# A change to a kernel

A Trainium2 kernel in Tile for eight cores. Each change is traced through the code before it is run; then its result is given, and at the end why.

## The inputs

From the reference program:

~~~python
D_MODEL = 1024
BATCH = 1
SEQ = 256
DEPTH = 2
DEC_BATCH = 1
DEC_SEQ = 256
PAST_LEN = 128
BRANCH_WIDTH = 512
N_BRANCHES = 5
DIFF_HEADS = 4
DIFF_HEAD_DIM = 64
DIFF_V_DIM = 128
PARTIAL_ROPE_DIM = DIFF_HEAD_DIM // 4
ROPE_THETA = 500000.0
SC_KERNEL = 3
CONF_KERNEL = 31
MLA_HEADS = 4
MLA_NOPE = 64
MLA_ROPE = 32
MLA_V = 128
MLA_Q_RANK = 256
MLA_KV_RANK = 128
MLA_ROPE_THETA = 10000.0
MEM_HEADS = 4
MEM_HEAD_DIM = 128
N_MEM = 256
Q_BLOCK = 128
EPS = 1e-6
IN_SPLITS = (
    DIFF_HEADS * 2 * DIFF_HEAD_DIM, DIFF_HEADS * 2 * DIFF_HEAD_DIM, DIFF_HEADS * DIFF_V_DIM, BRANCH_WIDTH,
    BRANCH_WIDTH, BRANCH_WIDTH, BRANCH_WIDTH, BRANCH_WIDTH,
    2 * BRANCH_WIDTH, BRANCH_WIDTH,
    MLA_Q_RANK, MLA_KV_RANK, MLA_ROPE, BRANCH_WIDTH,
    MEM_HEADS * MEM_HEAD_DIM, BRANCH_WIDTH,
    N_BRANCHES * D_MODEL,
)
IN_COLS = sum(IN_SPLITS)
kernel_name = "hybrid_parallel_gated_encoder"
_drawn_inputs = setup_float32
def setup_float32(seed: int = 0) -> dict:
    key = jax.random.key(0)
    ks = jax.random.split(key, 32)
    f32 = jnp.float32
    n = lambda k, shape, s=1.0: (jax.random.normal(k, shape, f32) * s)
    gain = lambda k, shape: 1.0 + 0.02 * jax.random.normal(k, shape, f32)
    return {
        "x_prompt": n(ks[0], (BATCH, SEQ, D_MODEL)),
        "x_sample": n(ks[1], (DEC_BATCH, DEC_SEQ, D_MODEL)),
        "mem_prompt": n(ks[2], (BATCH, N_MEM, D_MODEL)),
        "mem_sample": n(ks[3], (DEC_BATCH, N_MEM, D_MODEL)),
        "norm_pre": gain(ks[4], (DEPTH, D_MODEL)),
        "w_in": n(ks[5], (DEPTH, D_MODEL, IN_COLS), D_MODEL ** -0.5),
        "diff_lambda": n(ks[6], (DEPTH, 4, DIFF_HEAD_DIM), 0.1),
        "diff_subln": gain(ks[7], (DEPTH, DIFF_V_DIM)),
        "sconv_w": n(ks[8], (DEPTH, SC_KERNEL, BRANCH_WIDTH), SC_KERNEL ** -0.5),
        "conf_dw_w": n(ks[9], (DEPTH, CONF_KERNEL, BRANCH_WIDTH), CONF_KERNEL ** -0.5),
        "conf_dw_b": n(ks[10], (DEPTH, BRANCH_WIDTH), 0.02),
        "conf_ln_g": gain(ks[11], (DEPTH, BRANCH_WIDTH)),
        "conf_ln_b": n(ks[12], (DEPTH, BRANCH_WIDTH), 0.02),
        "mla_q_norm": gain(ks[13], (DEPTH, MLA_Q_RANK)),
        "mla_w_uq": n(ks[14], (DEPTH, MLA_Q_RANK, MLA_HEADS * (MLA_NOPE + MLA_ROPE)), MLA_Q_RANK ** -0.5),
        "mla_kv_norm": gain(ks[15], (DEPTH, MLA_KV_RANK)),
        "mla_w_ukv": n(ks[16], (DEPTH, MLA_KV_RANK, MLA_HEADS * (MLA_NOPE + MLA_V)), MLA_KV_RANK ** -0.5),
        "mem_norm": gain(ks[17], (DEPTH, D_MODEL)),
        "mem_w_kv": n(ks[18], (DEPTH, D_MODEL, 2 * MEM_HEADS * MEM_HEAD_DIM), D_MODEL ** -0.5),
        "w_branch": n(ks[19], (DEPTH, N_BRANCHES, BRANCH_WIDTH, D_MODEL), BRANCH_WIDTH ** -0.5),
        "w_out": n(ks[20], (DEPTH, D_MODEL, D_MODEL), D_MODEL ** -0.5),
        "norm_post": gain(ks[21], (DEPTH, D_MODEL)),
    }
def setup_float32(seed=0):
    import zlib
    import numpy as np
    out = dict(_drawn_inputs(seed))
    spreads = {}
    factors = {'diff_subln': 11.534,
     'conf_dw_b': 2.847,
     'conf_ln_g': 14.619,
     'conf_ln_b': 30.85,
     'mla_q_norm': 8.0,
     'mla_kv_norm': 8.0,
     'mem_norm': 8.0}
    for name, (base, spread) in spreads.items():
        noise = np.random.default_rng([zlib.crc32(name.encode()), seed]).standard_normal(out[name].shape)
        drawn = base * np.exp(spread * noise) if base else spread * noise
        out[name] = __import__('jax').numpy.asarray(drawn.astype(out[name].dtype))
    for name, factor in factors.items():
        out[name] = (out[name] * factor).astype(out[name].dtype)
    return out
def setup_inputs():
    return {k: jnp.asarray(v).astype(jnp.bfloat16) for k, v in setup_float32(0).items()}
~~~

## The kernel

This version passes the check below. Parts that the changes do not touch are left out, as marked.

~~~python
import math
from contextlib import ExitStack
import numpy as np
import concourse.bass as bass
from concourse import mybir
from concourse.kernels.custom_comms.operand import DstId, remote_transfer
from concourse.kernels.custom_comms.subchip_allgather import plan
from concourse.libnrt import PhysicalAddress, get_dma_mask_from_physical, logical_to_physical_core_id
BF = mybir.dt.bfloat16
HF = mybir.dt.float16
F32 = mybir.dt.float32
AF = mybir.ActivationFunctionType
ALU = mybir.AluOpType
AX = mybir.AxisListType
P = 128
T = 256
D = 1024
EPS = 1e-6
GROUP = [list(range(8))]
(A_Q, A_K, A_V, A_Z, B_B, B_C, B_X, B_Z, C_A, C_B, C_Z, D_CQ, D_CKV, D_KR, D_Z, E_Q, E_Z, GATES) = (
    0, 512, 1024, 1536, 2048, 2560, 3072, 3584, 4096, 4608, 5120, 5632, 5888, 6016, 6048, 6560, 7072, 7584)
def input_shard_spec():
    return {}
def _rope_consts():
    pos = np.arange(T, dtype=np.float32)
    def tab(rd, theta):
        inv = np.float32(theta) ** (-(np.arange(0, rd, 2, dtype=np.float32) / rd))
        ang = pos[:, None] * inv[None, :]
        return np.cos(ang).T, np.sin(ang).T
    def fill(cm, sm, r, base, rd, theta):
        c, s = tab(rd, theta)
        h = rd // 2
        for d in range(h):
            cm[base + d] = c[d]
            cm[base + h + d] = c[d]
            sm[base + d] = s[d]
            sm[base + h + d] = s[d]
            r[base + d, base + h + d] = -1.0
            r[base + h + d, base + d] = 1.0
# ... lines 40 to 44 left out
    eye = np.eye(P, dtype=np.float32)
    gsum = (np.arange(P)[:, None] % 32 == np.arange(P)[None, :] % 32).astype(np.float32) / D
    return (np.concatenate([eye, gsum], axis=1).astype(np.float16),
            np.concatenate([rd_.T, rm.T, cd, sd, cm, sm], axis=1).astype(np.float16))
def kernel(tc, ins, outs):
    with ExitStack() as es:
        kernel = _Kernel(tc, ins, outs, es)
        with tc.manual_schedule():
            kernel.run()
class _Kernel:
    DOUBLE = ("ga", "gb", "bc", "bx")
    def __init__(self, tc, ins, outs, es):
        self.tc, self.ins, self.outs, self.nc = tc, ins, outs, tc.nc
# ... lines 58 to 63 left out
        self.wk = es.enter_context(tc.sbuf_pool(name="wk", bufs=2))
# ... lines 65 to 73 left out
    def load_x(self, pre):
        x = self.cst.tile([P, 2, 2, T], BF, name=f"own_{pre}")
        for t in range(2):
            for j, n in enumerate(("prompt", "sample")):
                src = self.ins[f"{pre}_{n}"][0].rearrange("(t r i) c -> t r i c", t=2, r=4)[t][bass.ds(self.q, 1)]
                self.nc.sync.dma_start(out=x[:, j, t, :], in_=src.rearrange("o i (g c) -> (o g) i c", g=4))
        return x
    def mine(self, x):
        return x[:, bass.ds(self.st, 1), :, :].rearrange("p a t c -> p (a t) c")
    def load_gain(self):
        self.rows = self.cst.tile([64, 2, P], BF, name="rows")
        self.nc.sync.dma_start(out=self.rows[0:8], in_=self.ins["norm_pre"].rearrange("l (k c) -> k l c", c=P))
    def load_first(self):
        ins, rows = self.ins, self.rows
        qs = bass.ds(self.q * P, P)
        for out, src in ((rows[8:39], ins["conf_dw_w"].rearrange("l k c -> k l c")[:, :, qs]),
                         (rows[39:42], ins["sconv_w"].rearrange("l k c -> k l c")[:, :, qs]),
                         (rows[42:44], ins["mla_q_norm"].rearrange("l (k c) -> k l c", c=P)),
                         (rows[44:45], ins["mla_kv_norm"].rearrange("l (o c) -> o l c", o=1))):
            self.nc.sync.dma_start(out=out, in_=src)
    def small_loads(self):
        ins, cst = self.ins, self.cst
        qs = bass.ds(self.q * P, P)
        one = lambda ap: ap.rearrange("l (o c) -> o l c", o=1)
        self.rowz = cst.tile([4, 2, P], BF, name="rowz")
        self.gp = cst.tile([P, 2, T], BF, name="gp")
        self.dl = cst.tile([P, 2, 4 * 64], BF, name="dl")
# ... lines 101 to 110 left out
        for g in range(4):
            todo.append((self.gp[32 * g:32 * g + 32], ins["norm_post"][:, g * T:(g + 1) * T].partition_broadcast(32)))
        for out, src in todo:
            yield self.nc.sync.dma_start(out=out, in_=src)
    def hold(self, ap):
        n = self.nheld = getattr(self, "nheld", -1) + 1
        if n == 0:
            self.token = self.cst.tile([1, 128], BF, name="token")
        self.nc.sync.dma_start(out=self.token[0:1, n:n + 1], in_=ap if ap.dtype == BF else ap.bitcast(BF))
    def prep_gain(self, li):
        nc = self.nc
        ps = self.pt.tile([P, 8, P], BF, name="tr")
        nc.tensor.transpose(ps[:, 0, 0:8], self.rows[0:8, li, :], self.identb[0:8, 0:8])
        g = self.cst.tile([P, 8], F32, name=f"gn{li}")
        nc.vector.tensor_copy(g[:], ps[:, 0, 0:8])
        self.S[li]["gn"] = g
    def wload(self, li, key, src, shape, cols):
        t = self.w1.tile(shape, BF, name=f"w{key}", bufs=2 if key in self.DOUBLE else 1)
        self.W[li][key] = t
        self.paced(t, src.rearrange("(k p) c -> p k c", p=P)[:, :, cols])
    def paced(self, t, src):
        if t.shape[1] < 4 and t.shape[2] < T:
            self.nc.sync.dma_start(out=t[:], in_=src)
            return
        big = t.shape[1] == 8 or not self.skipped
        self.skipped = not big
        if big and len(self.flight) >= 3:
            self.hold(self.flight[-3][0:1, 0, 0:1])
        self.nc.sync.dma_start(out=t[:], in_=src)
        self.flight.append(t)
        next(self.smalls, None)
    def load_win(self, li, *names):
        cols = dict(ga=C_A, gb=C_B, bc=B_C, bx=B_X, aq=A_Q, ak=A_K, av=A_V, bb=B_B, bz=B_Z, eq=E_Q, cz=C_Z, az=A_Z, dz=D_Z, ez=E_Z)
        for n in names:
            self.wload(li, n, self.ins["w_in"][li], [P, 8, P], bass.ds(self.q * P + cols[n], P))
    def load_latent(self, li):
        self.wload(li, "cq", self.ins["w_in"][li], [P, 8, 416], slice(D_CQ, D_CQ + 416))
    def load_heads(self, li):
        self.wload(li, "uq", self.ins["mla_w_uq"][li], [P, 2, 96], bass.ds(self.q * 96, 96))
        self.wload(li, "ukv", self.ins["mla_w_ukv"][li], [P, 1, 192], bass.ds(self.q * 192, 192))
    def load_mem_w(self, li):
        for key, c in (("mk", 0), ("mv", 512)):
            self.wload(li, key, self.ins["mem_w_kv"][li], [P, 8, P], bass.ds(self.q * P + c, P))
    def load_gates(self, li, *which):
        for i in which:
            self.wload(li, f"g{i}", self.ins["w_in"][li], [P, 8, T], bass.ds(self.q * T + GATES + i * D, T))
    def load_late(self, li):
        self.load_gates(li, 4, 1, 0, 3, 2)
        for i in (1, 0, 3, 2, 4):
            self.wload(li, f"b{i}", self.ins["w_branch"][li][i], [P, 4, T], bass.ds(self.q * T, T))
        t = self.w1.tile([P, 2, D], BF, name="wo")
        self.W[li]["o"] = t
        self.paced(t, self.ins["w_out"][li][bass.ds(self.q * T, T), :].rearrange("(m p) c -> p m c", p=P))
    def rsqrt(self, out, ss, scale):
        nc, (n, m) = self.nc, out.shape
        v = self.sm.tile([P, m], F32, name=f"rv{m}")
        if scale == 1.0:
            nc.vector.tensor_scalar(out=v[0:n], in0=ss, scalar1=EPS, scalar2=None, op0=ALU.add)
        else:
            nc.vector.tensor_scalar(out=v[0:n], in0=ss, scalar1=scale, scalar2=EPS, op0=ALU.mult, op1=ALU.add)
        nc.gpsimd.tensor_tensor(out=out, in0=v[0:n], in1=self.mhalf[0:n, 0:m], op=ALU.pow)
    def row_ss(self, xs, scale):
        nc, n = self.nc, len(xs)
        ss = self.sm.tile([P, n], F32, name=f"rowss{n}")
        for t, x in enumerate(xs):
            jk = self.wk.tile([P, T], BF, name="rowjk", tag="junk")
            if t == 1:
                nc.vector.scalar_tensor_tensor(out=jk[:], in0=x, scalar=scale * scale, in1=x, op0=ALU.mult, op1=ALU.mult,
                                               accum_out=ss[:, t:t + 1])
                continue
            nc.scalar.activation(out=jk[:], in_=x, func=AF.Square, scale=scale, accum_out=ss[:, t:t + 1])
        return ss
    def row_r(self, ss):
        nc, n = self.nc, ss.shape[1]
        st = self.pt.tile([P, 512], F32, name="st", tag="tr")
        nc.tensor.matmul(st[:, 0:n], lhsT=self.gsum[:], rhs=ss[:], start=True, stop=True)
        r = self.sm.tile([P, n], F32, name=f"rowr{n}", bufs=3)
        self.rsqrt(r[:], st[:, 0:n], 1.0)
        return r
    def row_rms(self, xs, scale):
        return self.row_r(self.row_ss(xs, scale))
    def rows_hb(self, x, r):
        hb = self.wk.tile([P, T], HF, name="hb")
        self.nc.vector.tensor_scalar(out=hb[:], in0=x, scalar1=r, scalar2=None, op0=ALU.mult)
        return hb
    def rows_T(self, hb, pairs):
        nc = self.nc
        ps = self.pt.tile([P, 8, P], HF, name="tr")
        for j in range(2):
            nc.tensor.transpose(ps[:, j, :], hb[:, j * P:(j + 1) * P], self.ident)
        for dst, gain in pairs:
            nc.vector.tensor_tensor(out=dst.rearrange("p (g j) i -> p j g i", j=2),
                                    in0=ps[:, 0:2, :].rearrange("p j (g i) -> p j g i", g=4),
                                    in1=gain.rearrange("p (g j) -> p j g", j=2).unsqueeze(3).to_broadcast([P, 2, 4, 32]), op=ALU.mult)
    def prep_first(self, li):
        nc, cst, sl = self.nc, self.cst, self.S[li]
        ps = self.pt.tile([P, 8, P], BF, name="tr")
        nc.tensor.transpose(ps[:, 0, 0:45], self.rows[0:45, li, :], self.identb[0:45, 0:45])
        cv = cst.tile([P, 45], F32, name=f"cv{li}")
        nc.vector.tensor_copy(cv[:], ps[:, 0, 0:45])
        cvd = cst.tile([P, 34], BF, name=f"cvd{li}")
        nc.vector.tensor_scalar_mul(cvd[:, 0:31], cv[:, 8:39], 0.5)
        nc.vector.tensor_copy(cvd[:, 31:34], cv[:, 39:42])
        cvf = cst.tile([P, 34], F32, name=f"cvf{li}")
        nc.vector.tensor_copy(cvf[:], cvd[:])
        sl.update(gl=cv[:, 42:45], dg=cst.tile([P, 34, P], BF, name="dg", bufs=1), cvd=cvd, cvf=cvf)
    def prep_small(self, li):
        nc, cst, sl = self.nc, self.cst, self.S[li]
        ps = self.pt.tile([P, 8, P], BF, name="tr")
        nc.tensor.transpose(ps[:, 0, 0:4], self.rowz[:, li, :], self.identb[0:4, 0:4])
        lam0 = 0.8 - 0.6 * math.exp(-0.3 * li)
        dv = cst.tile([P, 4], F32, name=f"dv{li}")
        nc.vector.tensor_scalar_mul(dv[:, 0:1], ps[:, 0, 3:4], (1.0 - lam0) * 0.5)
        nc.vector.tensor_scalar_mul(dv[:, 1:3], ps[:, 0, 1:3], 0.5)
        nc.vector.tensor_copy(dv[:, 3:4], ps[:, 0, 0:1])
        sl.update(dv=dv)
    def prep_post(self):
        for li in range(2):
            gph = self.cst.tile([P, T], BF, name=f"gph{li}")
            self.nc.vector.tensor_scalar_mul(gph[:], self.gp[:, li, :], 0.5)
            self.S[li]["gph"] = gph
    def diag_act(self, li, a, b):
        sl = self.S[li]
        for j in range(a, b):
            self.nc.scalar.activation(out=sl["dg"][:, j, :], in_=self.identb, func=AF.Copy, scale=sl["cvf"][:, j:j + 1])
    def diag(self, li, a, b, eng=None):
        sl = self.S[li]
        (eng or self.nc.gpsimd).tensor_tensor(out=sl["dg"][:, a:b, :], in0=self.identb.unsqueeze(1).to_broadcast([P, b - a, P]),
                                              in1=sl["cvd"][:, a:b].unsqueeze(2).to_broadcast([P, b - a, P]), op=ALU.mult)
    def prep_lam(self, li):
        nc, sm, sl = self.nc, self.sm, self.S[li]
        lam0 = 0.8 - 0.6 * math.exp(-0.3 * li)
        dl = self.dl[:, li, :].rearrange("p (a b) -> p a b", a=4)
        j = sm.tile([P, 64], F32, name="dlj")
        acc = sm.tile([P, 2], F32, name="dla")
        for a in range(2):
            nc.vector.scalar_tensor_tensor(out=j[:], in0=dl[:, 2 * a], scalar=1.0, in1=dl[:, 2 * a + 1],
                                           op0=ALU.mult, op1=ALU.mult, accum_out=acc[:, a:a + 1])
        ex = sm.tile([P, 2], F32, name="dle")
        nc.scalar.activation(out=ex[:], in_=acc[:], func=AF.Exp)
        lam = self.cst.tile([P, 1], F32, name=f"lam{li}")
        nc.vector.tensor_sub(lam[:], ex[:, 0:1], ex[:, 1:2])
        nc.vector.tensor_scalar_add(lam[:], lam[:], lam0)
        sl["lam"] = lam
    def proj(self, w, rhs, o):
        for k in range(8):
            self.nc.tensor.matmul(o, lhsT=w[:, k, :], rhs=rhs(k), start=(k == 0), stop=(k == 7))
    def projT(self, w, rhs):
        ps = self.pp.tile([P, 512], F32, name="pj")
        o = ps[:, 0:T]
        self.proj(w, rhs, o)
        return o
    def tokmajor(self, lhs, rhs_of_k, nk, name):
        nc = self.nc
        ps = self.pp.tile([P, 512], F32, name="pj")
        for t in range(2):
            for k in range(nk):
                nc.tensor.matmul(ps[:, t * P:(t + 1) * P], lhsT=lhs(k, t), rhs=rhs_of_k(k), start=(k == 0), stop=(k == nk - 1))
        v = self.wk.tile([P, 2, P], HF, name=name, bufs=1)
        nc.scalar.copy(out=v[:].rearrange("p a b -> p (a b)"), in_=ps[:, 0:2 * P])
        return v
    def rope_mm(self, raw, n, rot):
        rp = self.pa.tile([P, 2, T], F32, name="at")
        self.nc.tensor.matmul(rp[0:n].rearrange("p a b -> p (a b)"), lhsT=rot[0:n, 0:n],
                              rhs=raw[0:n].rearrange("p a b -> p (a b)"), start=True, stop=True)
        return rp
    def rope_dve(self, raw, rp, n, cos, sin):
        nc = self.nc
        o = self.wk.tile([P, 2, T], HF, name="qk", bufs=1)
        t1 = self.wk.tile([P, 2, T], HF, name="qkt", bufs=1)
        bc = lambda tab: tab[0:n].unsqueeze(1).to_broadcast([n, 2, T])
        nc.vector.tensor_tensor(out=o[0:n], in0=raw[0:n], in1=bc(cos), op=ALU.mult)
        nc.vector.tensor_tensor(out=t1[0:n], in0=rp[0:n], in1=bc(sin), op=ALU.mult)
        nc.vector.tensor_tensor(out=o[0:n], in0=o[0:n], in1=t1[0:n], op=ALU.add)
        return o
    def recip(self, ssum):
        r = self.sm.tile([P, 2], F32, name="rs", bufs=4)
        self.nc.vector.reciprocal(r[:], ssum[:])
        return r
    def normed(self, p, r):
        pn = self.wk.tile([P, 2, T], HF, name="pn")
        for t in range(2):
            self.nc.vector.tensor_scalar(out=pn[:, t, :], in0=p[:, t, :], scalar1=r[:, t:t + 1], scalar2=None, op0=ALU.mult)
        return pn
    def scores(self, qT, kT, scale):
        nc = self.nc
        sp = self.pa.tile([P, 2, T], F32, name="at")
        for t in range(2):
            nc.tensor.matmul(sp[:, t, :], lhsT=qT[:, t * P:(t + 1) * P], rhs=kT, start=True, stop=True)
        m = self.sm.tile([P, 2], F32, name="m")
        nc.vector.reduce_max(m[:], sp[:], axis=AX.X)
        nm = self.sm.tile([P, 2], F32, name="nm")
        nc.vector.tensor_scalar_mul(nm[:], m[:], -scale)
        p = self.wk.tile([P, 2, T], HF, name="p", bufs=3)
        ssum = self.sm.tile([P, 2], F32, name="ssum", bufs=4)
        for t in range(2):
            nc.scalar.activation(out=p[:, t, :], in_=sp[:, t, :], func=AF.Exp, bias=nm[:, t:t + 1], scale=scale,
                                 accum_out=ssum[:, t:t + 1])
        return p, ssum
    def transp(self, a):
        nc = self.nc
        ps = self.pt.tile([P, 8, P], HF, name="tr")
        for t in range(2):
            for kt in range(2):
                nc.tensor.transpose(ps[:, kt * 2 + t, :], a[:, t, kt * P:(kt + 1) * P], self.ident)
        o = self.wk.tile([P, 2, T], HF, name="aT")
        nc.scalar.copy(out=o[:].rearrange("p a b -> p (a b)"), in_=ps[:, 0:4, :].rearrange("p a b -> p (a b)"))
        return o
    def silu2(self, li, name, hT):
        return self.silu2_tail(name, self.projT(self.W[li][name], hT))
    def silu2_tail(self, name, ps):
        nc = self.nc
        th = self.wk.tile([P, T], BF, name="th")
        nc.scalar.activation(out=th[:], in_=ps, func=AF.Tanh, scale=0.5)
        o = self.wk.tile([P, T], BF, name=f"s2{name}", bufs=1)
        nc.vector.scalar_tensor_tensor(out=o[:], in0=th[:], scalar=1.0, in1=ps, op0=ALU.add, op1=ALU.mult)
        return o
    def to(self, phys):
        pa = PhysicalAddress.from_phys(phys)
        return [DstId(rid=pa.rid, pnc=pa.pnc)]
    def sent(self, src):
        self.unread.append(src)
        return self.done
    def settle(self):
        if self.unread:
            self.cc.wait_inc(self.done, 16 * len(self.unread), acquire_for_writing=self.unread, block_collective=True)
        self.unread = []
    def send4(self, cc, slot, dst, src, sem):
        done = self.sent(src)
        for arm in self.tc.SwitchCoreId([mybir.EngineType.Pool], n=128):
            me = plan(4, arm.node_id_4 & 1)[arm.pa.phys]
            cc.remote_dma_fused([remote_transfer(dst_ids=self.to(w.dst), dma_engine_mask=w.engines, remote_sem=sem.sem,
                                                 src=src, dst=slot(me.rank)) for w in me.writes], local_sem=done)
        cc.wait_inc(sem, 16, acquire=[dst], expected_ns=2200)
    def scatter4(self, cc, dst, src, sem):
        for arm in self.tc.SwitchCoreId([mybir.EngineType.Pool], n=128):
# ... lines 347 to 349 left out
            for w in me.writes:
                rd = pl[w.dst].rank
                engines = [e for e in range(16) if w.engines >> e & 1]
                for g in range(4):
                    transfers.append(remote_transfer(
                        dst_ids=self.to(w.dst), dma_engine_mask=1 << engines[g], remote_sem=sem.sem,
                        src=src[32 * rd:32 * rd + 32, g * T:(g + 1) * T], dst=dst[32 * g:32 * g + 32, me.rank, :]))
            cc.remote_dma_fused(transfers)
        cc.wait_inc(sem, 16, acquire=[dst], expected_ns=2200)
    def send_rank0(self, cc, dst, src, sem):
        for arm in self.tc.SwitchCoreId([mybir.EngineType.Pool], n=128):
            r8 = arm.logical % 8
            p0 = logical_to_physical_core_id(arm.logical - r8, arm.node_id_4 & 1, trn_type="TRN2")
            mask = get_dma_mask_from_physical(arm.pa.phys, p0)
            engines = [e for e in range(16) if mask >> e & 1][:8]
            st, r = r8 // 4, r8 % 4
            cc.remote_dma_fused([remote_transfer(
                dst_ids=self.to(p0), dma_engine_mask=(1 << engines[2 * g]) | (1 << engines[2 * g + 1]), remote_sem=sem.sem,
                src=src[32 * g:32 * g + 32, :], dst=dst[32 * r:32 * r + 32, st, g * T:(g + 1) * T]) for g in range(4)])
            if r8 == 0:
                cc.wait_inc(sem, 64, acquire=[dst], expected_ns=2200)
    def run(self):
        nc, tc, cst, ev = self.nc, self.tc, self.cst, self.ev
        c1, c2 = _rope_consts()
        self.evf = [ev.tile([P, 2, D], BF, name=f"evf{t}") for t in range(2)]
        self.mhalf = cst.tile([P, 8], F32, name="mhalf")
        nc.vector.memset(self.mhalf[:], -0.5)
        self.ones = cst.tile([P, 1], BF, name="ones")
# ... lines 378 to 380 left out
        idn = cst.tile([P, 2 * P], HF, name="idn")
        nc.scalar.dma_start(out=idn[:], in_=nc.inline_tensor(c1, name="kident")[:])
        self.ident = idn[:, 0:P]
        warm = cst.tile([P, 1], F32, name="warm")
# ... lines 385 to 388 left out
        table = cst.tile([P, 2 * P + 4 * T], HF, name="table")
# ... lines 390 to 396 left out
        self.mrows = cst.tile([8, 2, P], BF, name="mrows")
        self.nc.sync.dma_start(out=self.mrows[:], in_=self.ins["mem_norm"].rearrange("l (k c) -> k l c", c=P))
        idb = cst.tile([P, P], BF, name="identb")
        nc.vector.tensor_copy(idb[:], self.ident)
        self.identb = idb[:]
        self.gsum = cst.tile([P, P], F32, name="gsum")
        nc.vector.tensor_copy(self.gsum[:], idn[:, P:2 * P])
        self.evh = ev.tile([P, 8, 8, 32], HF, name="evh")
        self.evm = [ev.tile([P, 8, 8, 32], HF, name=f"evm{li}") for li in range(2)]
        self.evc = ev.tile([P, 4, 4, 2, 32], HF, name="evlat")
        self.evs = ev.tile([P, 4, 4], F32, name="evs")
        self.evx = [ev.tile([P, 4, T], BF, name=f"ev{n}") for n in "abcde"]
        self.evz = [ev.tile([P, 4, T], BF, name=f"evz{t}") for t in range(2)]
        shared = [e[:] for e in [self.evh, *self.evm, self.evc, self.evs, *self.evx, *self.evz, *self.evf]]
        with tc.collective(replica_groups=GROUP, shared_outs=shared, sems=28) as cc:
            self.cc, self.sem, self.unread = cc, iter(cc.sems), []
            self.done = next(self.sem)
            self.hs = cst.tile([P, 2, 8, 32], HF, name="hs")
# ... lines 415 to 417 left out
            self.prep_gain(0)
            r = self.row_r(ss)
            hb = [self.rows_hb(self.x[t], r[:, t:t + 1]) for t in range(2)]
            for t in range(2):
                self.rows_T(hb[t], [(self.hs[:, t], self.S[0]["gn"][:])])
            self.send_rows(self.evh, self.hs)
            self.hold(self.hs[0:1, 1, 7, 31:32])
            self.smalls = self.small_loads()
            self.load_win(0, "ga", "bc", "bx", "aq", "ak")
            self.ownm = self.load_x("mem")
            nc.sync.dma_start(out=table[:], in_=nc.inline_tensor(c2, name="ktable")[:])
            self.load_win(0, "av")
# ... lines 430 to 437 left out
        for t in range(2):
            for s in range(2):
                nc.sync.dma_start(out=self.outs[s][0, t * P:(t + 1) * P, :], in_=self.evf[t][:, s, :])
    def send_rows(self, dst, src):
        cc, sem, done = self.cc, next(self.sem), self.sent(src[:])
        for arm in self.tc.SwitchCoreId([mybir.EngineType.Pool], n=128):
            me = plan(4, arm.node_id_4 & 1)[arm.pa.phys]
            transfers = []
            for w in me.writes:
                engines = [e for e in range(16) if w.engines >> e & 1]
                for t in range(2):
                    transfers.append(remote_transfer(
                        dst_ids=self.to(w.dst), dma_engine_mask=(1 << engines[2 * t]) | (1 << engines[2 * t + 1]), remote_sem=sem.sem,
                        src=src[:, t].rearrange("p k i -> p (k i)"), dst=dst[:, 4 * t + me.rank].rearrange("p k i -> p (k i)")))
            cc.remote_dma_fused(transfers, local_sem=done)
        cc.wait_inc(sem, 16, acquire=[dst[:]], expected_ns=2600)
    def H(self, t=None):
        a, b = (0, 8) if t is None else (4 * t, 4 * t + 4)
        return lambda k: self.evh[:, a:b, k, :]
    def contiguous(self, src, name):
        c = self.wk.tile([P, 8, 2, P], HF, name=name, bufs=1)
        for t in range(2):
            self.nc.vector.tensor_copy(c[:, :, t, :].rearrange("p k (r i) -> p k r i", r=4),
                                       src[:, 4 * t:4 * t + 4].rearrange("p r k i -> p k r i"))
        return c
    def mem_ss(self):
        x = self.mine(self.ownm)
        ss = self.sm.tile([P, 2], F32, name="memss")
        jk = self.wk.tile([P, T], BF, name="rowjk", tag="junk")
        for t in range(2):
            self.nc.scalar.activation(out=jk[:], in_=x[:, t, :], func=AF.Square, accum_out=ss[:, t:t + 1])
        return x, ss
    def mem_gain(self):
        nc, gm = self.nc, []
        for li in range(2):
            ps = self.pt.tile([P, 8, P], BF, name="tr")
            nc.tensor.transpose(ps[:, 0, 0:8], self.mrows[:, li, :], self.identb[0:8, 0:8])
            gm.append(self.cst.tile([P, 8], F32, name=f"gm{li}"))
            nc.vector.tensor_copy(gm[li][:], ps[:, 0, 0:8])
        return gm
    def mem_b(self, x, gm, r):
        self.ms = [self.wk.tile([P, 2, 8, 32], HF, name=f"ms{li}", bufs=1) for li in range(2)]
        hb = [self.rows_hb(x[:, t, :], r[:, t:t + 1]) for t in range(2)]
        for t in range(2):
            self.rows_T(hb[t], [(self.ms[li][:, t], gm[li][:]) for li in range(2)])
        self.send_rows(self.evm[0], self.ms[0])
    def mem_k(self, li):
        mc = self.contiguous(self.evm[li], "tokc")
        kep = self.projT(self.W[li]["mk"], lambda k: self.evm[li][:, :, k, :])
        ke = self.wk.tile([P, T], HF, name="ke", bufs=1)
        self.nc.scalar.copy(out=ke[:], in_=kep)
        return mc, ke
    def mem_v(self, li, mc):
        return self.tokmajor(lambda k, t: mc[:, k, t, :], lambda k: self.W[li]["mv"][:, k, :], 8, "ve")
    def mem_kv(self, li):
        mc, ke = self.mem_k(li)
        return ke, self.mem_v(li, mc)
    def latent_mm(self, li, ps, t, a=0, b=8):
        for k in range(a, b):
            self.nc.tensor.matmul(ps[32 * t:32 * t + 32, 0:416], lhsT=self.hs[:, t, k, :], rhs=self.W[li]["cq"][:, k, :],
                                  start=(k == 0), stop=(k == 7))
    def latent_a(self, li, ps):
        nc, wk, sm, gl = self.nc, self.wk, self.sm, self.S[li]["gl"]
        jk = wk.tile([P, 384], BF, name="jk", tag="junk")
        ss = sm.tile([P, 2], F32, name="ss2")
# ... lines 503 to 505 left out
        r = sm.tile([P, 2], F32, name="r2")
        self.rsqrt(r[0:64], ss[0:64], 1.0)
        c = wk.tile([P, 416], HF, name="cn", bufs=1)
        nc.scalar.copy(out=c[0:64, 384:416], in_=ps[0:64, 384:416])
        nc.vector.tensor_scalar(out=c[0:64, 0:256], in0=ps[0:64, 0:256], scalar1=r[0:64, 0:1], scalar2=None, op0=ALU.mult)
        nc.vector.tensor_scalar(out=c[0:64, 256:384], in0=ps[0:64, 256:384], scalar1=r[0:64, 1:2], scalar2=None, op0=ALU.mult)
        return c
    def latent_b(self, li, c):
        nc, wk, gl = self.nc, self.wk, self.S[li]["gl"]
        tp = self.pt.tile([P, 8, P], HF, name="tr")
# ... lines 516 to 518 left out
        cs = wk.tile([P, 4, 64], HF, name="cs", bufs=1)
# ... lines 520 to 525 left out
    def lat(self, s, n=P):
        return self.evc[0:n, :, s, :, :].rearrange("p r t i -> p t r i")
    def out_rows(self, li, t, yb):
        nc, w = self.nc, self.W[li]
        zb = self.wk.tile([P, D], BF, name="zb", bufs=1)
        for h in range(2):
            zp = self.pp.tile([P, 512], F32, name="pj")
            for m in range(2):
                nc.tensor.matmul(zp[:], lhsT=yb[:, m * P:(m + 1) * P], rhs=w["o"][:, m, h * 512:(h + 1) * 512],
                                 start=(m == 0), stop=(m == 1))
            (nc.scalar.copy if h == 0 else nc.vector.tensor_copy)(out=zb[:, h * 512:(h + 1) * 512], in_=zp[:])
        return zb
    def post_a1(self, li, t):
        sp = self.pa.tile([P, 512], F32, name="sp", tag="at")
        for r in range(4):
            self.nc.tensor.matmul(sp[:, 0:T], lhsT=self.identb, rhs=self.evz[t][:, r, :], start=(r == 0), stop=(r == 3))
        ss = self.row_ss([sp[:, 0:T]], 0.5)
        sg = self.wk.tile([P, T], F32, name="sg", tag="yt")
        self.nc.vector.tensor_tensor(out=sg[:], in0=sp[:, 0:T], in1=self.S[li]["gph"][:], op=ALU.mult)
        self.sg = sg, ss
    def post_a2(self, li, t):
        nc, wk = self.nc, self.wk
        sg, ss = self.sg
        rz = self.row_r(ss)
        if li == 1:
            o = wk.tile([P, T], BF, name="fin")
        else:
            o = self.cst.tile([P, T], F32, name=f"x1_{t}")
        nc.vector.scalar_tensor_tensor(out=o[:], in0=sg[:], scalar=rz[:], in1=self.x[t], op0=ALU.mult, op1=ALU.add)
        if li == 1:
            self.send_rank0(self.cc, self.evf[t][:], o, next(self.sem))
        self.x[t] = o[:]
    def post_ss(self, t):
        self.ssn = self.row_ss([self.x[t]], 1.0)
    def post_a3(self):
        self.rnext = self.row_r(self.ssn)
    def post_b(self, t):
        self.rows_T(self.rows_hb(self.x[t], self.rnext[:]), [(self.hs[:, t], self.S[1]["gn"][:])])
        view = self.evh[:].rearrange("p a k i -> p a (k i)")
        self.send4(self.cc, lambda r: view[:, 4 * t + r, :], self.evh[:, 4 * t:4 * t + 4],
                   self.hs[:, t].rearrange("p k i -> p (k i)"), next(self.sem))
    def layer(self, li):
        nc, tc, wk, sm, cc = self.nc, self.tc, self.wk, self.sm, self.cc
        w, sl = self.W[li], self.S[li]
        evs, evx = self.evs, self.evx
        H = self.H()
        v32 = lambda ap: ap.rearrange("p (t r i) -> p t r i", t=2, r=4)
        names = (("gb", "ga"), ("bc", "bx"), ("aq", "ak"))
        pairs = [None] * 3
        def pair(n, t=None, js=(0, 1)):
            if pairs[n] is None:
                pairs[n] = self.pp.tile([P, 2, T], F32, name="pr", tag="pj")
            for j in js:
                o = pairs[n][:, j, :] if t is None else pairs[n][:, j, t * P:(t + 1) * P]
                self.proj(w[names[n][j]], self.H(t), o)
        hc = wk.tile([P, 8, 2, P], HF, name="tokc", bufs=1)
        def hcopy(t):
            nc.vector.tensor_copy(hc[:, :, t, :].rearrange("p k (r i) -> p k r i", r=4),
                                  self.evh[:, 4 * t:4 * t + 4].rearrange("p r k i -> p k r i"))
        def va_mm(ps, t):
            for k in range(8):
                nc.tensor.matmul(ps[:, t * P:(t + 1) * P], lhsT=hc[:, k, t, :], rhs=w["av"][:, k, :], start=(k == 0), stop=(k == 7))
        def va_out(ps):
            va = wk.tile([P, 2, P], HF, name="va", bufs=1)
            nc.scalar.copy(out=va[:].rearrange("p a b -> p (a b)"), in_=ps[:, 0:T])
            return va
        cin = wk.tile([P, T + 30], HF, name="cin", bufs=1)
        bin_ = wk.tile([P, T + 2], BF, name="bin", bufs=1)
        raw = wk.tile([P, 2, T], HF, name="raw")
        def pair_c():
            gb, ga = pairs[0][:, 0, :], pairs[0][:, 1, :]
            th = wk.tile([P, T], BF, name="th")
            nc.scalar.activation(out=th[:], in_=gb, func=AF.Tanh, scale=0.5)
            nc.vector.scalar_tensor_tensor(out=cin[:, 15:15 + T], in0=th[:], scalar=1.0, in1=ga, op0=ALU.add, op1=ALU.mult)
        def pair_b():
            bcs = wk.tile([P, T], BF, name="bcs", bufs=1)
            nc.scalar.copy(out=bcs[:], in_=pairs[1][:, 0, :])
            nc.vector.tensor_tensor(out=bin_[:, 1:1 + T], in0=bcs[:], in1=pairs[1][:, 1, :], op=ALU.mult)
        def pads():
            nc.vector.memset(cin[:, 0:15], 0.0)
            nc.vector.memset(cin[:, T + 15:T + 30], 0.0)
            nc.vector.memset(bin_[:, 0:1], 0.0)
            nc.vector.memset(bin_[:, T + 1:T + 2], 0.0)
        order = ((1, 0), (3, 2), (4,))
        tg, ysum = {}, {}
        def gates(t, group, pool=None):
            ps = (pool or self.pp).tile([P, 512], F32, name="gt", tag="at" if pool else "pj")
# ... lines 613 to 619 left out
            g = wk.tile([P, n], BF, name=f"tg{group}")
            nc.scalar.activation(out=g[:], in_=ps[:, 0:n], func=AF.Tanh, scale=0.5)
            if group == 0:
                nc.vector.tensor_scalar(out=g[:], in0=g[:], scalar1=1.0, scalar2=None, op0=ALU.add)
            tg[t, group] = g
        def branch(t, group):
            ps = self.pp.tile([P, 512], F32, name="pj")
# ... lines 627 to 633 left out
            if group == 0:
                bs = wk.tile([P, 2 * T], BF, name="bs", bufs=1)
                nc.scalar.copy(out=bs[:], in_=ps[:])
                pr = wk.tile([P, 2 * T], BF, name="prod", bufs=1)
                nc.gpsimd.tensor_tensor(out=pr[:], in0=bs[:], in1=g[:], op=ALU.mult)
                ysum[t] = wk.tile([P, T], F32, name="ysum")
                nc.gpsimd.tensor_tensor(out=ysum[t][:], in0=pr[:, 0:T], in1=pr[:, T:2 * T], op=ALU.add)
            elif group == 1:
                yt = wk.tile([P, 2 * T], F32, name="yt2", bufs=1)
                nc.vector.scalar_tensor_tensor(out=yt[:], in0=g[:], scalar=1.0, in1=ps[:], op0=ALU.add, op1=ALU.mult)
                ysum[t, 1] = wk.tile([P, T], F32, name="ysum1", bufs=1)
                nc.vector.tensor_tensor(out=ysum[t, 1][:], in0=yt[:, 0:T], in1=yt[:, T:2 * T], op=ALU.add)
                nc.vector.tensor_tensor(out=ysum[t][:], in0=ysum[t][:], in1=ysum[t, 1][:], op=ALU.add)
            else:
                yt = wk.tile([P, T], F32, name="yt")
                nc.vector.scalar_tensor_tensor(out=yt[:], in0=g[:], scalar=1.0, in1=ps[:, 0:T], op0=ALU.add, op1=ALU.mult)
                yb = wk.tile([P, T], BF, name="yb")
                nc.vector.tensor_tensor(out=yb[:], in0=ysum[t][:], in1=yt[:], op=ALU.add)
                return yb
        def conv(js, start=False, stop=False):
            for j in js:
                nc.tensor.matmul(ups[:, 0:T], lhsT=sl["dg"][:, j, :], rhs=cin[:, j:j + T], start=start and j == js[0],
                                 stop=stop and j == js[-1])
        lps = self.po.tile([P, 512], F32, name="po")
        if li == 0:
            hsc = wk.tile([P, 8, 2, 32], HF, name="hsc", bufs=1)
            for t in range(2):
                nc.scalar.copy(out=hsc[:, :, t, :], in_=self.hs[:, t])
            for k in range(8):
                nc.tensor.matmul(lps[0:64, 0:416], lhsT=hsc[:, k].rearrange("p t i -> p (t i)"), rhs=w["cq"][:, k, :],
                                 start=(k == 0), stop=(k == 7))
            self.prep_first(0)
            self.diag(0, 0, 8)
            self.diag(0, 15, 23, nc.vector)
            self.diag(0, 23, 31, nc.vector)
            lat = self.latent_a(li, lps)
            self.diag(0, 8, 15)
            pads()
            pair(0)
            pair_c()
            pair(1, js=(0,))
            self.latent_b(li, lat)
            self.diag(0, 31, 34)
            ups = self.po.tile([P, 512], F32, name="po")
            conv(range(15, 31), start=True)
            pair(1, js=(1,))
            pair(2)
            nc.scalar.copy(out=raw[:], in_=pairs[2][:])
            pair_b()
            conv(range(5))
            rp = self.rope_mm(raw, P, self.rotd)
            qk = self.rope_dve(raw, rp, P, self.cosd, self.sind)
            hcopy(0)
            hcopy(1)
            memx, mss = self.mem_ss()
            conv(range(5, 15), stop=True)
        else:
            self.post_a1(0, 1)
            self.latent_mm(li, lps, 0, 0, 3)
            pads()
            self.post_a2(0, 1)
            self.latent_mm(li, lps, 0, 3, 8)
            self.post_ss(1)
            pair(0, 0)
            self.post_a3()
            pair(1, 0)
            self.post_b(1)
            self.hold(self.hs[0:1, 1, 7, 31:32])
            self.flight = []
            self.load_heads(1)
            self.load_win(1, "bz", "bb", "az", "dz", "eq", "ez", "cz")
            self.load_late(1)
            pair(2, 0)
            hcopy(0)
            vps = self.pa.tile([P, 512], F32, name="vps", tag="at")
            va_mm(vps, 0)
# ... lines 710 to 713 left out
            ups = self.po.tile([P, 512], F32, name="po")
            pair(1, 1)
            self.latent_b(li, lat)
            pair_b()
            pair(2, 1)
            nc.scalar.copy(out=raw[:], in_=pairs[2][:])
            hcopy(1)
            conv(range(8), start=True)
            va_mm(vps, 1)
            rp = self.rope_mm(raw, P, self.rotd)
            va = va_out(vps)
        if li == 1:
            qk = self.rope_dve(raw, rp, P, self.cosd, self.sind)
            conv(range(8, 31), stop=True)
        u = wk.tile([P, T], HF, name="u", bufs=1)
        u2 = wk.tile([P, T], BF, name="u2", bufs=1)
        pr = [self.scores(qk[c * 64:(c + 1) * 64, 0, :], qk[c * 64:(c + 1) * 64, 1, :], 0.125) for c in range(2)]
        if li == 0:
            vps = self.pp.tile([P, 512], F32, name="pj")
            va_mm(vps, 0)
            va_mm(vps, 1)
            va = va_out(vps)
            self.prep_small(0)
            self.prep_lam(0)
        dv, lam = sl["dv"], sl["lam"]
        nc.vector.tensor_scalar_add(u[:], ups[:, 0:T], dv[:, 3:4])
        nc.vector.tensor_tensor(out=u2[:], in0=u[:], in1=u[:], op=ALU.mult)
        bz = self.silu2(li, "bz", H)
        bb = self.projT(w["bb"], H)
        if li == 0:
            mem = memx, self.mem_gain(), self.row_r(mss)
        stp = self.pt.tile([P, 512], F32, name="stp", tag="tr")
        for t in range(2):
            nc.tensor.matmul(stp[:, t:t + 1], lhsT=u[:, t * P:(t + 1) * P], rhs=self.ones[:], start=True, stop=True)
            nc.tensor.matmul(stp[:, 2 + t:3 + t], lhsT=u2[:, t * P:(t + 1) * P], rhs=self.ones[:], start=True, stop=True)
        sb_ps = self.po.tile([P, 512], F32, name="po")
        for j in range(3):
            nc.tensor.matmul(sb_ps[:, 0:T], lhsT=sl["dg"][:, 31 + j, :], rhs=bin_[:, j:j + T], start=(j == 0), stop=(j == 2))
        stm = wk.tile([P, 4], F32, name="stm", bufs=1)
        nc.vector.tensor_copy(stm[:], stp[:, 0:4])
        if li == 1:
            self.settle()
        self.send4(cc, lambda r: evs[:, r, :], evs[:], stm[:], next(self.sem))
        bbz = wk.tile([P, T], BF, name="bbz", bufs=1)
        nc.vector.scalar_tensor_tensor(out=bbz[:], in0=bb, scalar=0.5, in1=bz[:], op0=ALU.mult, op1=ALU.mult)
        omb = wk.tile([P, T], BF, name="omb", bufs=1)
        nc.vector.tensor_tensor(out=omb[:], in0=bbz[:], in1=sb_ps[:, 0:T], op=ALU.mult)
        self.send4(cc, lambda r: evx[1][:, r, :], evx[1][:], omb[:], next(self.sem))
        qd = self.pp.tile([P, 512], F32, name="pj")
        for k in range(2):
            nc.tensor.matmul(v32(qd[0:96, 0:T]), lhsT=w["uq"][:, k, :], rhs=self.lat(k), start=(k == 0), stop=(k == 1))
        nc.tensor.matmul(v32(qd[0:64, T:2 * T]), lhsT=w["ukv"][:, 0, 0:64], rhs=self.lat(2), start=True, stop=True)
        rawd = wk.tile([P, 2, T], HF, name="raw")
        nc.vector.tensor_copy(v32(rawd[64:96, 1, :]), self.evc[64:96, :, 3, :, :].rearrange("p r t i -> p t r i"))
        ckv = wk.tile([P, T], HF, name="ckv", bufs=1)
        nc.vector.tensor_copy(v32(ckv[:]), self.lat(2))
        nc.scalar.copy(out=rawd[0:96, 0, :], in_=qd[0:96, 0:T])
        nc.scalar.copy(out=rawd[0:64, 1, :], in_=qd[0:64, T:2 * T])
        az_ps = self.projT(w["az"], H)
        if li == 0:
            self.mem_b(*mem)
        if li == 0:
            self.prep_first(1)
            self.diag(1, 0, 16)
        az = self.silu2_tail("az", az_ps)
        rs = [self.recip(s) for p, s in pr]
        lr = sm.tile([P, 2], F32, name="lr")
        nc.vector.tensor_scalar(out=lr[:], in0=rs[1][:], scalar1=lam[:], scalar2=None, op0=ALU.mult)
        acomb = wk.tile([P, 2, T], HF, name="acomb", bufs=1)
        for t in range(2):
            tmp = wk.tile([P, T], HF, name="atmp")
            nc.vector.tensor_scalar(out=tmp[:], in0=pr[1][0][:, t, :], scalar1=lr[:, t:t + 1], scalar2=None, op0=ALU.mult)
            nc.vector.scalar_tensor_tensor(out=acomb[:, t, :], in0=pr[0][0][:, t, :], scalar=rs[0][:, t:t + 1],
                                           in1=tmp[:], op0=ALU.mult, op1=ALU.subtract)
        rp = self.rope_mm(rawd, 96, self.rotm)
        qkd = self.rope_dve(rawd, rp, 96, self.cosm, self.sinm)
        vd = self.tokmajor(lambda k, t: ckv[:, t * P:(t + 1) * P], lambda k: w["ukv"][:, 0, 64:192], 1, "vd")
        dz_ps = self.projT(w["dz"], H)
        if li == 0:
# ... lines 793 to 796 left out
        eq = wk.tile([P, T], HF, name="eq", bufs=1)
# ... lines 798 to 802 left out
        oa = self.po.tile([P, 512], F32, name="po")
# ... lines 804 to 807 left out
        ssa = sm.tile([P, 2], F32, name="ssa")
        jka = wk.tile([P, T], BF, name="jka", tag="junk")
# ... lines 810 to 812 left out
        sts = wk.tile([P, 4], F32, name="sts", bufs=1)
        nc.vector.tensor_reduce(out=sts[:], in_=evs[:].rearrange("p r f -> p f r"), axis=AX.X, op=ALU.add)
        mv = wk.tile([P, 4], F32, name="mvv", bufs=1)
        nc.vector.tensor_scalar_mul(mv[:], sts[:], 1.0 / 512)
        var = wk.tile([P, 2], F32, name="var", bufs=1)
        nc.vector.tensor_tensor(out=var[:], in0=mv[:, 0:2], in1=mv[:, 0:2], op=ALU.mult)
        nc.vector.tensor_sub(var[:], mv[:, 2:4], var[:])
        cols = wk.tile([P, 4], F32, name="cols", bufs=1)
# ... lines 821 to 826 left out
        chi = wk.tile([P, 4], BF, name="chi", bufs=1)
        nc.vector.tensor_copy(chi[:], cols[:])
        clo = wk.tile([P, 4], BF, name="clo", bufs=1)
        nc.vector.tensor_sub(clo[:], cols[:], chi[:])
        pnd = self.normed(pd, rd)
        ra = sm.tile([P, 2], F32, name="ra")
        self.rsqrt(ra[:], ssa[:], 1.0 / 128)
        on = wk.tile([P, T], HF, name="on", bufs=1)
        for t in range(2):
            nc.vector.tensor_scalar(out=on[:, t * P:(t + 1) * P], in0=oa[:, t * P:(t + 1) * P], scalar1=ra[:, t:t + 1],
                                    scalar2=None, op0=ALU.mult)
        cz_ps = self.projT(w["cz"], H)
        gates(0, 2)
        bcp = self.pa.tile([P, 4, P], F32, name="at")
# ... lines 841 to 845 left out
        otp = self.pt.tile([P, 8, P], HF, name="tr")
        for t in range(2):
            nc.tensor.transpose(otp[:, t, :], on[:, t * P:(t + 1) * P], self.ident)
        un = wk.tile([P, T], F32, name="un", bufs=1)
# ... lines 850 to 852 left out
        thc = wk.tile([P, T], BF, name="thc", bufs=1)
        nc.scalar.activation(out=thc[:], in_=un[:], func=AF.Tanh, scale=dv[:, 1:2], bias=dv[:, 2:3])
        oma = wk.tile([P, T], BF, name="oma", bufs=1)
# ... lines 856 to 858 left out
        def values(pT, v, z, i):
            ps = self.po.tile([P, 512], F32, name="po")
            for kt in range(2):
                nc.tensor.matmul(ps[:, 0:T], lhsT=v[:, kt, :], rhs=pT[:, kt, :], start=(kt == 0), stop=(kt == 1))
            om = wk.tile([P, T], BF, name=f"om{i}", bufs=1)
            nc.vector.scalar_tensor_tensor(out=om[:], in0=ps[:, 0:T], scalar=0.5, in1=z[:], op0=ALU.mult, op1=ALU.mult)
            return om
# ... lines 866 to 869 left out
        nc.vector.tensor_scalar(out=un[:], in0=un[:], scalar1=dv[:, 1:2], scalar2=dv[:, 2:3], op0=ALU.mult, op1=ALU.add)
        uc = wk.tile([P, T], BF, name="uc", bufs=1)
        nc.vector.scalar_tensor_tensor(out=uc[:], in0=thc[:], scalar=1.0, in1=un[:], op0=ALU.add, op1=ALU.mult)
        omc = wk.tile([P, T], BF, name="omc", bufs=1)
        nc.vector.scalar_tensor_tensor(out=omc[:], in0=uc[:], scalar=0.5, in1=cz[:], op0=ALU.mult, op1=ALU.mult)
        self.send4(cc, lambda r: evx[2][:, r, :], evx[2][:], omc[:], next(self.sem))
        gates(0, 0)
        pTe = self.transp(pne)
        gates(0, 1)
        ome = values(pTe, ve, ez, 4)
        self.send4(cc, lambda r: evx[4][:, r, :], evx[4][:], ome[:], next(self.sem))
        if li == 0:
            self.prep_gain(1)
            self.prep_small(1)
            self.prep_lam(1)
            self.prep_post()
            self.send_rows(self.evm[1], self.ms[1])
            self.hold(ome[0:1, T - 1:T])
            self.load_latent(1)
            self.load_mem_w(1)
            self.load_win(1, "gb", "ga")
            self.diag(1, 16, 25, nc.vector)
        branch(0, 0)
        def hold_for(ap, *loads):
            if li == 0:
                self.hold(ap)
                self.flight = []
                for f, *a in loads:
                    f(1, *a)
        branch(0, 1)
        gates(1, 0)
        yb = branch(0, 2)
        gates(1, 1)
# ... lines 903 to 930 left out
~~~

## The check

Each version is built for the chip and then run in the instruction-level simulator with its race detector on. The run must end, and the outputs must be finite and agree with the reference within bounds. A version can fail by a data race, a semaphore race, a deadlock, NaN or inf, wrong values, a read of memory that it has not written, or a refusal by the build. The simulator fills memory that was never written with NaN and refuses most reads of bytes that still belong to an earlier tile. Tile gives a tile its slot at its first write; tiles of one tag take their slots in the order in which the code first writes them, while other ready work may be reordered; a deadlock over slots is found when the kernel is built.

## Change 1, to the kernel above

~~~diff
--- before.py
+++ after.py
@@ -475,12 +475,17 @@
             gm.append(self.cst.tile([P, 8], F32, name=f"gm{li}"))
             nc.vector.tensor_copy(gm[li][:], ps[:, 0, 0:8])
         return gm
-    def mem_b(self, x, gm, r):
-        self.ms = [self.wk.tile([P, 2, 8, 32], HF, name=f"ms{li}", bufs=1) for li in range(2)]
-        hb = [self.rows_hb(x[:, t, :], r[:, t:t + 1]) for t in range(2)]
-        for t in range(2):
-            self.rows_T(hb[t], [(self.ms[li][:, t], gm[li][:]) for li in range(2)])
-        self.send_rows(self.evm[0], self.ms[0])
+    def mem_hb(self, x, r):
+        self.hbm = []
+        for t in range(2):
+            hb = self.wk.tile([P, T], HF, name=f"hbm{t}", bufs=1)
+            self.nc.vector.tensor_scalar(out=hb[:], in0=x[:, t, :], scalar1=r[:, t:t + 1], scalar2=None, op0=ALU.mult)
+            self.hbm.append(hb)
+    def mem_b(self, li, gm):
+        ms = self.wk.tile([P, 2, 8, 32], HF, name=f"ms{li}", bufs=1)
+        for t in range(2):
+            self.rows_T(self.hbm[t], [(ms[:, t], gm[:])])
+        self.send_rows(self.evm[li], ms)
     def mem_k(self, li):
         mc = self.contiguous(self.evm[li], "tokc")
         kep = self.projT(self.W[li]["mk"], lambda k: self.evm[li][:, :, k, :])
@@ -663,6 +668,7 @@
                 nc.tensor.matmul(lps[0:64, 0:416], lhsT=hsc[:, k].rearrange("p t i -> p (t i)"), rhs=w["cq"][:, k, :],
                                  start=(k == 0), stop=(k == 7))
             self.prep_first(0)
+            gm = self.mem_gain()
             self.diag(0, 0, 8)
             self.diag(0, 15, 23, nc.vector)
             self.diag(0, 23, 31, nc.vector)
@@ -683,10 +689,9 @@
             conv(range(5))
             rp = self.rope_mm(raw, P, self.rotd)
             qk = self.rope_dve(raw, rp, P, self.cosd, self.sind)
-            hcopy(0)
-            hcopy(1)
             memx, mss = self.mem_ss()
             conv(range(5, 15), stop=True)
+            memr = self.row_r(mss)
         else:
             self.post_a1(0, 1)
             self.latent_mm(li, lps, 0, 0, 3)
@@ -729,19 +734,23 @@
         u2 = wk.tile([P, T], BF, name="u2", bufs=1)
         pr = [self.scores(qk[c * 64:(c + 1) * 64, 0, :], qk[c * 64:(c + 1) * 64, 1, :], 0.125) for c in range(2)]
         if li == 0:
+            hcopy(0)
+            hcopy(1)
+            self.mem_hb(memx, memr)
             vps = self.pp.tile([P, 512], F32, name="pj")
             va_mm(vps, 0)
             va_mm(vps, 1)
             va = va_out(vps)
             self.prep_small(0)
             self.prep_lam(0)
+            self.prep_first(1)
         dv, lam = sl["dv"], sl["lam"]
         nc.vector.tensor_scalar_add(u[:], ups[:, 0:T], dv[:, 3:4])
         nc.vector.tensor_tensor(out=u2[:], in0=u[:], in1=u[:], op=ALU.mult)
         bz = self.silu2(li, "bz", H)
         bb = self.projT(w["bb"], H)
         if li == 0:
-            mem = memx, self.mem_gain(), self.row_r(mss)
+            self.mem_b(0, gm[0])
         stp = self.pt.tile([P, 512], F32, name="stp", tag="tr")
         for t in range(2):
             nc.tensor.matmul(stp[:, t:t + 1], lhsT=u[:, t * P:(t + 1) * P], rhs=self.ones[:], start=True, stop=True)
@@ -771,9 +780,6 @@
         nc.scalar.copy(out=rawd[0:64, 1, :], in_=qd[0:64, T:2 * T])
         az_ps = self.projT(w["az"], H)
         if li == 0:
-            self.mem_b(*mem)
-        if li == 0:
-            self.prep_first(1)
             self.diag(1, 0, 16)
         az = self.silu2_tail("az", az_ps)
         rs = [self.recip(s) for p, s in pr]
@@ -883,7 +889,7 @@
             self.prep_small(1)
             self.prep_lam(1)
             self.prep_post()
-            self.send_rows(self.evm[1], self.ms[1])
+            self.mem_b(1, gm[1])
             self.hold(ome[0:1, T - 1:T])
             self.load_latent(1)
             self.load_mem_w(1)
~~~

### Trace

1. Hunks in the diff's order.
 - `mem_b` is split. `mem_hb` writes two new `wk` tiles, `hbm0` and `hbm1` ([128, 256] HF, `bufs=1`). The new `mem_b(li, gm)` makes one `ms{li}`, fills it through `rows_T` (pool `pt`, tag `tr`) and sends it to `evm[li]`.
 - `gm = self.mem_gain()` moves up behind `prep_first(0)`; it uses `pt`/`tr`, `gm0` and `gm1`.
 - `hcopy(0)` and `hcopy(1)` leave the place before `mem_ss`; `memr = self.row_r(mss)` is added after the last conv group (`tr`, `rowr2`, `rv2`).
 - After `scores`, both `hcopy` calls, `mem_hb` and, after `prep_lam(0)`, `prep_first(1)` are inserted (`tr`, `cv1`, `cvd1`, `cvf1`, a `dg` tile).
 - `self.mem_b(0, gm[0])` replaces the `mem = ...` tuple, now ahead of `stp` and the `evs` send.
 - The old `mem_b(*mem)` and `prep_first(1)` after `az_ps` go; `diag(1, 0, 16)` stays.
 - `send_rows(self.evm[1], self.ms[1])` becomes `self.mem_b(1, gm[1])`.

2. Shapes and names of the split. `x[:, t, :]` comes from `mine(self.ownm)`, which is [128, 2, 256]; `r[:, t:t + 1]` is [128, 1] F32. `hbm{t}` is HF [128, 256], the same as the old `hb`. In `rows_T`, `hb[:, j * P:(j + 1) * P]` for j = 0, 1 covers columns 0-127 and 128-255, and the transposes go into an HF PSUM tile with the HF identity. The destination `ms[:, t]` is [128, 8, 32], which splits into (g=4, j=2). `gm[:]` is [128, 8]; `gm[0]` is the tile itself, so `[(ms[:, t], gm[:])]` is the pair expected. VectorE reads one tensor from PSUM and the gain from SBUF, so the limit of one PSUM input holds. Values per element are unchanged: the same scale, the same rounding to HF, the same gain.

3. Does every moved name exist at its use? `gm`, `memx`, `mss` and `memr` are bound in the first `if li == 0` of `layer`, and every later use is under `if li == 0`. `self.hbm` is set in `mem_hb` before `mem_b(0)`, and nothing printed rewrites it before `mem_b(1)`. `self.ms` has no printed reader left; lines 793-796 and 903-930 are left out and give no basis for a claim.

4. `mem_gain` early. It reads `self.mrows`, loaded in `run` before the collective opens, and `self.identb`, written there too. For li = 0 and 1 it takes one `tr` tile, transposes into it and copies it out to `gm0`, `gm1`. Each `tr` tile has its last reader right after its writer, so the next one waits only on an earlier VectorE copy. Both gains are written long before `rows_T` reads them.

5. `memr = self.row_r(mss)`. The writers of `mss` are the two Square activations with `accum_out`, columns 0 and 1. The matmul with `gsum` fills `st[:, 0:2]`; VectorE writes `v` from PSUM, and GpSimd computes `pow` on `v` and `mhalf`, both in SBUF, so GpSimd touches no PSUM. `rowr2` has three buffers; the earlier printed use is the `r` of `run`, already read. Can VectorE stall for ever in `mem_hb` on this Pool result? Pool has the latent exchange ahead of it; that waits for sends whose inputs precede it in every core's program, and none of them needs `mem_hb`. No cycle.

6. The moved `hcopy`. The reader is `va_mm`: `lhsT=hc[:, k, t, :]`, k = 0..7, t = 0 and 1. For t = 0 the copy fills `hc[:, :, 0, :]` from `evh[:, 0:4]`; for t = 1 it fills `hc[:, :, 1, :]` from `evh[:, 4:8]`. Both now stand directly before `vps`, so the bytes are written before PE reads them. No other printed read of `hc` lies in the gap. The `tokc` tag has one buffer and is next taken by `contiguous` in `mem_k`; its printed callers come after the `va_mm` reads. Could a peer's next-layer `evh` write overtake the later copy? The copy is followed on every core by `projT(w["bz"], H)`, `projT(w["az"], H)` and `projT(w["cz"], H)`, which read the same `evh` still later. A protocol that protects those reads protects this earlier one.

7. `prep_first(1)` ahead of the last layer-0 use of `dg`. Its `update` makes `dg=cst.tile([P, 34, P], BF, name="dg", bufs=1)`, one slot, while layer 0 still has `lhsT=sl["dg"][:, 31 + j, :]` for j = 0, 1, 2 to run. Does the new tile take the slot and lose blocks 31-33? A slot is given at the first write, not at `tile()`. Of the `cst` tiles, `prep_first` writes only `cv1`, `cvd1` and `cvf1`. The first write of the new `dg` is `self.diag(1, 0, 16)`, still after `az_ps` and thus after the `sb_ps` matmuls in program order. The Pool write waits for those PE reads, and they wait on nothing from it. `sl` in `layer(0)` is `S[0]`, so updating `S[1]` does not redirect it. The source `rows[0:45, 1, :]` was loaded with the same DMAs as layer 0's half.

8. PSUM slots around the moved calls. `mem_b(0)` runs while `bb` holds a `pj` tile, but takes only `tr` tiles, each drained by the VectorE multiply before `stp` needs one. `bb` is read later by `bbz`; no `pj` tile is first written between. `prep_first(1)` also uses only `tr`, after `vps` has been copied by `va_out`. In `mem_b(1)` the `tr` tiles follow `prep_small(1)`, whose tile is drained. No tile waits on a reader that sits after its own writer in the code.

9. Pool order and semaphores. `send_rows` runs `next(self.sem)` once per call; there are still two memory sends, so the total taken from `sems=28` is unchanged. `evm[0]` now takes its semaphore before `evs` and `evx[1]`, equally on every core, so each sender and its receiver name the same one. Its wait `cc.wait_inc(sem, 16, acquire=[dst[:]])` comes after the core's own send. That send needs only `hbm`, `gm` and the transposes. No core must have passed `evs` for it, so the new order closes no cycle.

10. `done` and `settle`. `self.unread.append(src)` still happens once per send with `local_sem=done`, so `16 * len(self.unread)` grows as before. The printed `settle` is under `li == 1`, after both memory sends; a call in left-out lines cannot be counted. No printed `settle` that runs in layer 0 lies between the old and new places. `ms0` and `ms1` have separate tags, and each is written once in the kernel, so neither source is overwritten during its DMA. `evm[li]` is likewise delivered once, and its arrival wait precedes printed readers.

11. Late `ms1`. `hbm0` and `hbm1` must survive to `mem_b(1)`. Their tags are their own with `bufs=1`, and no other printed tile uses these names; the former `hb` tag, which rotates, is no longer relied on. Their writer `mem_hb` runs once. `rows_T` then fills both halves t = 0 and t = 1 of `ms1` before `send_rows` reads it. New space is 2 × 512 bytes per partition; the total cannot be formed.

12. Weighing. The riskiest changes are the early `dg` tile and the long-lived `hbm` pair. The first closes at `self.diag(1, 0, 16)`, the first write, after the `sb_ps` reads; the second closes at `name=f"hbm{t}", bufs=1`. Semaphore order is symmetric and counts are equal. What remains is a reference in unseen lines or a space limit, neither supported by the printed code. The forecast is that the version passes.

Verdict before the run: it passes the check (chance of passing: 90 in 100).

### Result

The version passed the check.

## Why change 1 passed

A near version deadlocked:

~~~text
concourse.bass_interp.DeadlockException: Deadlock detected!
Tile ms_2135 (needed by I-2139, InstTensorTensor from kernel.py::202) is waiting for a slot of tag 'ms' (without tag= or offset=, a tile's tag is its name) of pool 'wk' (bufs=1); all of that tag's slots are held by ms_837.
If the tiles on a line above must be live at the same time, raise bufs= for their tag or give some of them another tag.
Core 0, ins I-2143, InstTensorTensor from kernel.py::202 deadlocked waiting for instruction I-2139, InstTensorTensor from kernel.py::202 to start in instruction I-2143
[cut]
~~~

From that version to this one:

~~~diff
--- before.py
+++ after.py
@@ -483,5 +483,5 @@
             self.hbm.append(hb)
     def mem_b(self, li, gm):
-        ms = self.wk.tile([P, 2, 8, 32], HF, name="ms", bufs=1)
+        ms = self.wk.tile([P, 2, 8, 32], HF, name=f"ms{li}", bufs=1)
         for t in range(2):
             self.rows_T(self.hbm[t], [(ms[:, t], gm[:])])
~~~

The change builds `ms1` late, in `mem_b(1, gm[1])` near the end of layer 0, while `ms0` was sent much earlier. `send_rows` calls `self.sent(src[:])`, which appends the source to `self.unread`. The printed `settle` passes that list as `acquire_for_writing=self.unread`, and its printed call stands under `li == 1`, after both memory sends.

The rule on the language side is that a tile's release depends on all of its accessors. So `ms0` is likely held until the settle wait, which comes later in the code than the first write of `ms1`. The message names `ms_837` as the tile in the slot, but not the access that still holds it there.

In the near version both tiles have `name="ms", bufs=1`. Tile `ms_2135` needs the only slot, `ms_837` holds it, and, if the settle wait is what holds it, the instruction that would end the hold is behind the write that is waiting. The build reports the held slot of tag `ms`, so there is no program.

`name=f"ms{li}"` gives each layer its own tag and slot, and the second tile waits for no slot. The kernel before the change was protected by the same name in its list comprehension, `name=f"ms{li}", bufs=1`. `hbm0` and `hbm1` are also separate tags, each written once.

On a chip. No chip run of this version is shown, and a pass in the simulator leaves that open.

The trace in hindsight. The forecast was right. Step 10 came closest: it placed the printed `settle` after both sends and noted that "`ms0` and `ms1` have separate tags". It used this only against overwriting, not against a slot cycle, and step 12 named `dg` and `hbm` as riskiest instead.

Step 5 is false in "that waits for sends": here `cc.wait_inc` without `block_collective=True` holds no engine, so the wait in each printed send helper does not hold Pool; the latent exchange's own call is left out. Step 6 is false in "directly before `vps`": `self.mem_hb(memx, memr)` stands between. Its "printed callers" of `mem_k` have no support either: only `mem_kv` calls it in the printed code, and no call of `mem_kv` is printed.

Step 6 also assumed a protocol for `evh`. Steps 3, 10 and 11 left unseen lines open, step 11 also the space total; the pass settles those for this build and simulation.

To carry over. When a tile that is the source of a remote send is rebuilt later from a helper called once per layer, check that its tag has a free slot until the `settle` that lists it, since with one slot the second first write can wait on a wait that comes after it.
